# A change to a kernel

A Trainium2 kernel in raw Bass. Each change is traced through the code before it is run; then its result is given, and at the end why.

## The inputs

From the reference program:

~~~python
D_MODEL = 1024
BATCH = 1
SEQ = 512
DEPTH = 1
SSM_WIDTH = D_MODEL // 2
SSM_GROUP = 16
SSM_GROUPS = SSM_WIDTH // SSM_GROUP
SSM_STATE = 64
DT_MIN = 1e-3
DT_MAX = 1e-1
MLA_HEADS = 8
MLA_NOPE = 64
MLA_ROPE = 32
MLA_V = 64
MLA_Q_LORA = 384
MLA_KV_LORA = 256
ROPE_THETA = 10000.0
Q_BLOCK = 128
N_BRANCHES = 2
IN_SPLITS = [SSM_WIDTH,
             SSM_WIDTH + MLA_Q_LORA,
             SSM_WIDTH + MLA_Q_LORA + MLA_KV_LORA,
             SSM_WIDTH + MLA_Q_LORA + MLA_KV_LORA + MLA_ROPE]
IN_WIDTH = SSM_WIDTH + MLA_Q_LORA + MLA_KV_LORA + MLA_ROPE + N_BRANCHES * D_MODEL
MEM_TOKENS = 256
MEM_HEADS = 4
MEM_HEAD_DIM = D_MODEL // MEM_HEADS
PEER_HEADS = 8
PEER_N_KEYS = 128
PEER_EXPERTS = PEER_N_KEYS * PEER_N_KEYS
PEER_KEY_DIM = 256
PEER_HALF = PEER_KEY_DIM // 2
PEER_TOPK = 16
PEER_TOKEN_BLOCK = 128
NORM_EPS = 1e-6
kernel_name = "hybrid_s5_mla_peer_encoder"
~~~

The reference program's inputs, by name, type and shape:

~~~text
x: float32 [1, 512, 1024]
mem: float32 [1, 256, 1024]
positions: int32 [1, 512]
g_mix: float32 [1, 1024]
w_in: float32 [1, 1024, 3232]
b_gate: float32 [1, 2048]
ssm_lam_re: float32 [1, 2, 32, 64]
ssm_lam_im: float32 [1, 2, 32, 64]
ssm_log_dt: float32 [1, 2, 32]
ssm_b_re: float32 [1, 2, 32, 64, 16]
ssm_b_im: float32 [1, 2, 32, 64, 16]
ssm_c_re: float32 [1, 2, 32, 16, 64]
ssm_c_im: float32 [1, 2, 32, 16, 64]
ssm_d: float32 [1, 512]
w_ssm_glu: float32 [1, 512, 2048]
g_q_lora: float32 [1, 384]
w_uq: float32 [1, 384, 768]
g_kv_lora: float32 [1, 256]
w_ukv: float32 [1, 256, 1024]
w_mla_o: float32 [1, 512, 1024]
w_out: float32 [1, 1024, 1024]
g_mem_q: float32 [1, 1024]
g_mem_kv: float32 [1, 1024]
w_mem_q: float32 [1, 1024, 1024]
w_mem_kv: float32 [1, 1024, 2048]
w_mem_o: float32 [1, 1024, 1024]
g_peer: float32 [1, 1024]
w_peer_q: float32 [1, 1024, 2048]
peer_sub_keys: float32 [1, 8, 2, 128, 128]
peer_u: float32 [1, 16384, 1024]
peer_v: float32 [1, 16384, 1024]
g_final: float32 [1024]
~~~

## The kernel

This version passes the check below. Parts that the changes do not touch are left out, as marked.

~~~python
import math
from contextlib import ExitStack
import numpy as np
import concourse.bass as bass
import concourse.mybir as mybir
F32 = mybir.dt.float32
I32 = mybir.dt.int32
U32 = mybir.dt.uint32
ALU = mybir.AluOpType
ACT = mybir.ActivationFunctionType
AX = mybir.AxisListType
P = 128
T, D = 512, 1024
NT, KD = T // P, D // P
EPS = 1e-6
SW, G, CG, NS = 512, 32, 16, 64
# ... lines 17 to 19 left out
GB = 8
NB = G // GB
NH, NOPE, ROPE, HV = 8, 64, 32, 64
QL, KVL = 384, 256
QD = NOPE + ROPE
MT, MH, MD = 256, 4, 256
PH, NK, KH, TOPK = 8, 128, 128, 16
NHS = 2 * PH
NG = NT * PH
VEC = {}
# ... lines 30 to 32 left out
    VEC[_n] = (_at, _w)
    _at += _w
NVEC = _at
# ... lines 36 to 47 left out
URING, VRING = 8, TOPK
DRING = 8
def host_constants():
# ... lines 51 to 57 left out
    c[cos_rows, C_ROPE + 2] = math.pi / 2
# ... lines 59 to 106 stand in the diff
    s = [(("u", 0), ("u", 3)), (("u", 1), ("u", 3)),
         (("c", 0), ("cq", 1)), (("c", 1), ("ckv", 0)), (("c", 2), ("kr",)),
         (("ukv",), ("K", NH - 1))]
# ... lines 110 to 117 stand in the diff
    s.append((("pq", 0), ("pT", KD - 1)))
# ... lines 119 to 121 left out
def encoder_layer(nc, x, mem, positions, g_mix, w_in, b_gate, ssm_lam_re, ssm_lam_im, ssm_log_dt,
# ... lines 123 to 126 left out
    with ctx:
# ... lines 128 to 135 left out
        vecrow = sb("vecrow", NVEC, P)
        vec = sb("vec", P, NVEC)
        stat = sb("stat", P, 104)
        H = sb("H", P, NT, D)
        XN = sb("XN", P, NT * D)
        FT = sb("FT", P, KD, T)
        slabs = sb("slabs", P, SLOTS * SLAB)
        R = sb("R", P, 28416)
        xn = XN[:, :].rearrange("p (t d) -> p t d", t=NT)
        def reg(lo, *shape, base=R, parts=P):
            n = int(np.prod(shape))
            v = base[0:parts, lo:lo + n]
            names = "abcd"[:len(shape)]
            if len(shape) > 1:
                v = v.rearrange(f"p ({' '.join(names)}) -> p {' '.join(names)}",
                                **dict(zip(names, shape)))
            return v
        Hf = H[:, :, :].rearrange("p t d -> p (t d)")
        U = reg(0, G, M)
        cqT, ckvT = reg(2048, 3, T), reg(3584, 2, T)
        VB = [reg(4608, GB, CH, CG), reg(5632, GB, CH, CG)]
        bb = [reg(6656, G, CG), reg(7168, G, CG)]
# ... lines 158 to 169 left out
        Craw = [reg(18688, NB, P), reg(19200, NB, P)]
        sm = reg(23296, 96, G)
        krT = reg(26368, T)
        mask = reg(26880, M)
        negC = reg(26944, G, CG)
        parrow = [reg(27456 + 128 * i, P, parts=G) for i in range(4)]
        drow = reg(27968, P, parts=G)
        dtrow = reg(28096, 2, parts=G)
# ... lines 178 to 185 left out
        V = reg(7680, NT, NH * HV)
        OT = reg(9728, 4, T)
# ... lines 188 to 192 left out
        Pm = [reg(16384, T), reg(16896, T)]
        PT = [reg(17408, NT, T), reg(19456, NT, T)]
# ... lines 195 to 205 stand in the diff
        PTm = [reg(16896, 2, T), reg(17920, 2, T)]
# ... lines 207 to 212 left out
        gprow = reg(23040, D)
# ... lines 214 to 233 left out
        junk = reg(17408, D)
# ... lines 235 to 240 left out
        d_cst, d_vec, d_par, d_x, d_ssm = [sem(n) for n in ("d_cst", "d_vec", "d_par", "d_x", "d_ssm")]
        d_res, d_wuq, d_pos, d_mem, d_key = [sem(n) for n in ("d_res", "d_wuq", "d_pos", "d_mem", "d_key")]
        d_grow, d_out, d_within = sem("d_grow"), sem("d_out"), sem("d_within")
        c_dve, c_act, c_pool, c_loop = [sem(n) for n in ("c_dve", "c_act", "c_pool", "c_loop")]
        sq_done, var_done, std_done, xn_done = [sem(n) for n in ("sq_done", "var_done", "std_done", "xn_done")]
# ... lines 246 to 249 left out
        lat_sq, lat_var, lat_std, lat_done = [sem(n) for n in ("lat_sq", "lat_var", "lat_std", "lat_done")]
        rope_arg, rope_sin, kr_done, qk_done = [sem(n) for n in ("rope_arg", "rope_sin", "kr_done", "qk_done")]
        negmax, p_done = sem("negmax"), sem("p_done")
        sig_done, mix_done = sem("sig_done"), sem("mix_done")
# ... lines 254 to 272 left out
        def await_full(eng, key):
            b, n = place[key]
            eng.wait_ge(filled[b], n + 1)
            return ps[b]
        def empty(key):
            return drained[place[key][0]]
        def await_drained(eng, key):
            b, n = place[key]
            eng.wait_ge(drained[b], n + 1)
        plan = slab_plan()
        slab_no = {k: i for i, (k, _) in enumerate(plan)}
        def slab(key, *shape):
            s = (slab_no[key] % SLOTS) * SLAB
            n = int(np.prod(shape))
            return slabs[:, s:s + n].rearrange("p (k n) -> p k n", k=shape[0])
        def slab_parts(key):
# ... lines 289 to 294 left out
            if kind == "c":
# ... lines 296 to 299 left out
                for i in range(2):
                    at = 128 + 64 * i
# ... lines 302 to 307 left out
            if kind == "mix":
                lo = P * key[1]
# ... lines 310 to 313 left out
            if kind == "gates":
                lo = SW + QL + KVL + ROPE + 128 * key[1]
# ... lines 316 to 318 left out
            w, lo = {"out": (w_out, 0), "mk": (w_mem_kv, 0), "mv": (w_mem_kv, D), "mq": (w_mem_q, 0),
# ... lines 320 to 323 left out
        for n, (key, _) in enumerate(plan):
            had[n % SLOTS] += 16 * len(slab_parts(key))
            slab_need.append(had[n % SLOTS])
        def await_slab(pe, key):
            n = slab_no[key]
            pe.wait_ge(slab_in[n % SLOTS], slab_need[n])
# ... lines 330 to 333 left out
        @block.sync
# ... lines 335 to 350 stand in the diff
                    b, k = place[plan[n - SLOTS][1]]
                    sp.wait_ge(filled[b], k + 1)
                for dst, src in slab_parts(key):
# ... lines 354 to 367 stand in the diff
                if q:
                    await_full(sp, ("Y", q - 1))
# ... lines 370 to 373 left out
            await_full(sp, ("Y", NB - 1))
            for k in range(3):
                src = w_uq[P * k:P * k + P, :].rearrange("p (h n) -> p h n", h=NH)
                sp.dma_start(wuq[:, k, :, 0:QD], src).then_inc(d_wuq, 16)
                sp.dma_start(wuq[:, k, :, QD:QD + 16], src[:, :, NOPE + 16:QD]).then_inc(d_wuq, 16)
                sp.dma_start(wuq[:, k, :, QD + 16:P], src[:, :, NOPE:NOPE + 16]).then_inc(d_wuq, 16)
# ... lines 380 to 391 stand in the diff
            with sp.Fori(1, PH) as h:
                sp.wait_ge(q_filled, h * 2)
                sp.dma_start(qw, w_peer_q[:, bass.ds(h * 256, 256)].rearrange("(k p) n -> p k n", p=P)).then_inc(qw_in, 16)
            for t in range(NT):
                sp.wait_ge(final_done, t + 1)
                sp.dma_start(out[0, P * t:P * t + P, :], xn[:, t, :]).then_inc(d_out, 16)
# ... lines 398 to 403 stand in the diff
        def _(act):
            own = [0]
            def settle(ins):
                own[0] += 1
                ins.then_inc(c_act, 1)
# ... lines 409 to 433 stand in the diff
                settle(act.activation(parrow[2][:, 64 * d:64 * d + 64],
# ... lines 435 to 445 stand in the diff
            act.activation(sm[:, 7:9, :], sm[:, 10:12, :], ACT.Sin).then_inc(trig_done, 1)
# ... lines 447 to 449 left out
            for q in range(G // 4):
                b = await_full(act, ("uT", q))
# ... lines 452 to 465 stand in the diff
                if q:
                    await_full(act, ("D", q - 1, NB - 1))
# ... lines 468 to 482 left out
                for s in range(NB):
                    b = await_full(act, ("D", q, s))
                    copy_out(("D", q, s), lags[:, 2 * s:2 * s + 2, :, :].rearrange("p g l c -> p (g l c)"),
                             b[0:CG, 0:2 * LAGS * CG])
# ... lines 487 to 492 stand in the diff
                act.activation(yq, yq, ACT.Gelu_apprx_tanh).then_inc(yg_done, 1)
            for m in range(3):
                act.activation(latsq[:, m, :], cqT[:, m, :], ACT.Square).then_inc(lat_sq, 1)
            for m in range(2):
                act.activation(latsq[:, 3 + m, :], ckvT[:, m, :], ACT.Square).then_inc(lat_sq, 1)
            act.wait_ge(s_done, 4 * NB)
# ... lines 499 to 523 left out
            def exponentials(i, key, width, bufs, negs, scale, base, tkey):
# ... lines 525 to 528 left out
                act.activation(bufs[i % 2], b[:, 0:width], ACT.Exp, scale=scale,
# ... lines 530 to 541 stand in the diff
                        if h >= 2:
# ... lines 543 to 551 stand in the diff
                    act.wait_ge(mix_done, i - 1)
                b = await_full(act, ("gate", i))
                act.activation(s[0], b[:, :], ACT.Sigmoid).then_inc(empty(("gate", i)), 1)
                for n, kind in enumerate(("gs", "gm")):
                    b = await_full(act, (kind, i))
# ... lines 557 to 574 stand in the diff
            features("g_mem_q", "hT", FT, T)
# ... lines 576 to 591 stand in the diff
                if not first:
# ... lines 593 to 607 left out
            def head(h, first=False, last=False):
                for t in range(NT):
# ... lines 610 to 617 left out
                    diagonals(g, t, first and t == 0)
# ... lines 619 to 625 stand in the diff
            gate_exponentials(0)
# ... lines 627 to 635 left out
        def _(dve):
            own = [0]
            def step(ins):
                own[0] += 1
                ins.then_inc(c_dve, 1)
                dve.wait_ge(c_dve, own[0])
            def tt(out, a, b, op):
                step(dve.tensor_tensor(out, a, b, op))
# ... lines 644 to 658 stand in the diff
                step(dve.tensor_scalar(n, src, 1.0 / TWO_PI, turn, ALU.mult, ALU.add))
                step(dve.tensor_scalar(n, n, ROUND, -ROUND, ALU.add, ALU.add))
# ... lines 661 to 666 left out
            dve.tensor_copy(vec[:, :], b[:, 0:NVEC]).then_inc(empty(("vec",)), 1)
# ... lines 668 to 670 left out
            dve.tensor_copy(sm[:, 0:4, :].rearrange("p a g -> p (a g)"), b[:, 0:4 * G]).then_inc(empty(("par",)), 1)
# ... lines 672 to 749 left out
            for q in range(NB):
# ... lines 751 to 785 left out
                dve.tensor_tensor(U[:, gs, :], b[:, :].rearrange("p (g m) -> p g m", g=GB), tv4[0],
                                  ALU.add).then_inc(empty(("Y", q)), 1)
                await_drained(dve, ("Y", q))
            for k, (key, n) in enumerate(((("qn",), QL), (("kvn",), KVL))):
                b = await_full(dve, key)
# ... lines 791 to 796 stand in the diff
            step(dve.tensor_scalar(tB, tC, 1.0 / TWO_PI, cst[:, C_ROPE + 1:C_ROPE + 2], ALU.mult, ALU.add))
            step(dve.tensor_scalar(tB, tB, ROUND, -ROUND, ALU.add, ALU.add))
            step(dve.scalar_tensor_tensor(tA, tB, -PI_HI, tC, ALU.mult, ALU.add))
            step(dve.scalar_tensor_tensor(tA, tB, -PI_MID, tA, ALU.mult, ALU.add))
# ... lines 801 to 813 stand in the diff
                step(dve.tensor_tensor(tA[64:96, :], src[64:96, :], TAB[64:96, :], ALU.mult))
                step(dve.tensor_tensor(tB[64:96, :], src[96:128, :], TAB[96:128, :], ALU.mult))
                return [dve.tensor_tensor(d[64:96, :], tA[64:96, :], tB[64:96, :], ALU.add) for d in dsts]
# ... lines 817 to 833 left out
            for i in range(NH * NT + 2):
# ... lines 835 to 840 left out
                if i >= 2:
                    h, qt = divmod(i - 2, NT)
                    if qt % 2 == 0:
                        b = await_full(dve, ("PT", i - 2))
                        if h >= 2:
# ... lines 846 to 851 stand in the diff
                await_drained(dve, ("gate", i))
                dve.tensor_tensor(s[3], b[:, :], s[0], ALU.mult).then_inc(empty(("val", i)), 1)
                await_drained(dve, ("val", i))
                await_drained(dve, ("gs", i))
                tt(s[3], s[3], s[1], ALU.mult)
                b = await_full(dve, ("mla", i))
                await_drained(dve, ("gm", i))
# ... lines 859 to 881 stand in the diff
                                b[:, :].rearrange("p (t n) -> p t n", t=2)).then_inc(empty(("Vm", n)), 1)
            for i in range(MH * NT + 2):
# ... lines 884 to 887 left out
                if i >= 2:
                    h, qt = divmod(i - 2, NT)
                    b = await_full(dve, ("PTm", i - 2))
                    if h >= 2:
# ... lines 892 to 906 stand in the diff
                ins.then_inc(c_loop, 1)
# ... lines 908 to 916 left out
            def scores(h):
                for s in range(2):
                    dve.wait_ge(s_filled, h * 2 + (s + 1))
                    lstep(dve.tensor_copy(SC[:, :, s, :], ps[6 + s][:, :].rearrange("p (t n) -> p t n", t=NT)),
                          apart=True)
                dve.sem_inc(s_copied, 1)
# ... lines 923 to 978 left out
            def final_variance(t):
# ... lines 980 to 991 stand in the diff
            dot_products(0, 0)
# ... lines 993 to 1013 left out
        def _(pe):
            def turn(key, pieces):
                b = take(pe, key)
                for dst, src in pieces(b):
                    n = src.shape[0]
                    last = pe.transpose(dst, src, ident[0:n, 0:n])
                last.then_inc(full(key), 1)
            def product(key, groups):
                b = take(pe, key)
                for dst, terms in groups(b):
                    for n, (lhs, rhs) in enumerate(terms):
                        last = pe.matmul(dst, lhs, rhs, start=(n == 0), stop=(n == len(terms) - 1))
                last.then_inc(full(key), 1)
            def columns(t):
                return slice(P * t, P * t + P)
            pe.wait_ge(d_cst, 16)
            pe.wait_ge(d_vec, 16 * 7)
# ... lines 1031 to 1042 stand in the diff
            await_slab(pe, ("u", 1))
            by_step = [FT[:, k, :].rearrange("p (n q) -> p q n", q=4) for k in range(KD)]
# ... lines 1045 to 1049 left out
            for q in range(4):
                await_drained(pe, ("u", q))
# ... lines 1052 to 1059 stand in the diff
            def block_prep(q):
# ... lines 1061 to 1081 left out
            for q in range(G // 4):
                await_drained(pe, ("uT", q))
# ... lines 1084 to 1089 stand in the diff
                pe.wait_ge(s_done, 4 * (q + 1))
# ... lines 1091 to 1115 left out
            def head_in(h):
                product(("Q", h), lambda b: [(b[:, :], [(wuq[:, k, h, :], cqT[:, k, :]) for k in range(3)])])
                product(("K", h), lambda b: [
                    (b[0:NOPE, :], [(ukv[:, k, P * h:P * h + NOPE], ckvT[:, k, :]) for k in range(2)])])
            head_in(0)
# ... lines 1121 to 1127 stand in the diff
                        pe.wait_ge(qk_done, h + 1)
                        await_drained(pe, ("K", h))
# ... lines 1130 to 1144 stand in the diff
                await_slab(pe, ("mix", i))
# ... lines 1146 to 1148 left out
                await_slab(pe, ("gates", i))
# ... lines 1150 to 1152 left out
                if i == 0:
                    for h in range(NH):
                        await_drained(pe, ("O", h))
# ... lines 1156 to 1170 stand in the diff
            for k in range(KD):
                await_drained(pe, ("mT", k))
            for n in range(4):
                await_slab(pe, ("mk", n))
                w = slab(("mk", n), 8, 256)
# ... lines 1176 to 1181 stand in the diff
                product(("Vm", n), lambda b: [
# ... lines 1183 to 1192 left out
            for m in range(KD):
                await_slab(pe, ("mq", m // 2))
# ... lines 1195 to 1197 left out
            for m in range(KD):
                await_drained(pe, ("Qm", m))
# ... lines 1200 to 1220 stand in the diff
            token_major("mo", OmT)
            pe.wait_ge(xn_done, before[4])
            for k in range(KD):
                turn(("pT", k), lambda b: [(b[:, columns(t)], xn[:, t, columns(k)]) for t in range(NT)])
            for k in range(KD):
                await_drained(pe, ("pT", k))
            def queries(h, s, first=False):
                if first and s == 0:
                    await_slab(pe, ("pq", 0))
                elif s == 0:
                    pe.wait_ge(qw_in, h * 16)
# ... lines 1232 to 1237 stand in the diff
                for t in range(NT):
# ... lines 1239 to 1251 left out
            def head(h, first=False, last=False):
# ... lines 1253 to 1258 stand in the diff
            for b in range(8):
# ... lines 1260 to 1265 stand in the diff
            head(PH - 1, last=True)
        @block.gpsimd
        def _(pool):
            own = [0]
            def step(ins):
                own[0] += 1
                ins.then_inc(c_pool, 1)
                pool.wait_ge(c_pool, own[0])
# ... lines 1274 to 1279 stand in the diff
            for r in range(2):
# ... lines 1281 to 1317 left out
            for q in range(NB):
                if q >= 2:
                    await_full(pool, ("Y", q - 2))
                for half in range(2):
                    lo = GB * q + NB * half
# ... lines 1323 to 1338 left out
            def u_row(g, t, s, first=False):
                if not first or s >= URING:
                    pool.wait_ge(dots, g * TOPK + (s - (URING - 1)))
                gather(Ub[s % URING], peer_u, idx[t], s, ld_u[s % URING])
            def v_row(g, t, s, first=False):
                if not first:
                    pool.wait_ge(v_summed, g * TOPK + (s - (VRING - 1)))
                gather(Vb[s], peer_v, idx[t], s, ld_v[s])
            def head(h, first=False, last=False):
                for t in range(NT):
# ... lines 1349 to 1351 left out
                        pool.wait_ge(idx_ready, g + 2)
# ... lines 1353 to 1363 stand in the diff
                head(h)
# ... lines 1365 to 1385 left out
~~~

## The check

Each version is built for the chip and then run in the instruction-level simulator with its race detector on. The run must end, and the outputs must be finite and agree with the reference within bounds. A version can fail by a data race, a semaphore race, a deadlock, NaN or inf, wrong values, a read of memory that it has not written, or a refusal by the build. The simulator fills memory that was never written with NaN and refuses most reads of bytes that still belong to an earlier tile.

## Change 1, to the kernel above

~~~diff
--- before.py
+++ after.py
@@ -59,48 +59,48 @@
     c[:, C_ROPE + 3] = 1.0
     c[96:112, C_ROPE + 3] = -1.0
     return c
+LATENT_JOBS = [(("cq", 0), 0, 0), (("cq", 1), 0, 128), (("cq", 2), 1, 0),
+               (("ckv", 0), 1, 128), (("ckv", 1), 2, 0), (("kr",), 2, 128)]
 def psum_jobs():
-    j = [("vec",), ("par",), ("C", 0), ("C", 1)]
-    j += [("xT", k) for k in range(KD)]
+    j = [("vec",), ("par",)]
+    j += [("xT", k) for k in range(KD)] + [("C", 0), ("C", 1)]
     j += [("u", q) for q in range(4)]
     j += [("uT", q) for q in range(G // 4)]
-    j += [("cq", m) for m in range(3)] + [("ckv", m) for m in range(2)] + [("kr",)]
     def prep(b):
         return [("bT", b, r, s) for r in range(2) for s in range(2)] + [("D", b, s) for s in range(NB)]
     j += prep(0) + [("X", 0, 0), ("X", 0, 1)]
     for b in range(NB):
         if b + 1 < NB:
-            j += prep(b + 1)
+            j += [key for key, _, _ in LATENT_JOBS[2 * b:2 * b + 2]] + prep(b + 1)
         j += [("Y", b)]
         if b + 1 < NB:
             j += [("X", b + 1, 0), ("X", b + 1, 1)]
     j += [("yt", q) for q in range(G // 4)] + [("yT", f) for f in range(4)] + [("qn",), ("kvn",)]
     j += [("V", kt) for kt in range(NT)] + [("Q", 0), ("K", 0)]
-    for i in range(NH * NT + 2):
+    for i in range(NH * NT + 3):
         h, qt = divmod(i, NT)
         if i < NH * NT:
             j.append(("S", i))
             if qt == 1 and h + 1 < NH:
                 j += [("Q", h + 1), ("K", h + 1)]
-        if i >= 2:
+        if 2 <= i < NH * NT + 2:
             j.append(("PT", i - 2))
-            if (i - 2) % NT == NT - 1:
-                j.append(("O", (i - 2) // NT))
+        if i >= 3 and (i - 3) % NT == NT - 1:
+            j.append(("O", (i - 3) // NT))
     for i in range(KD):
         j += [("val", i), ("gate", i), ("gs", i), ("gm", i), ("mla", i)]
-    j += [("out", n, p) for n in range(4) for p in range(2)]
-    j += [("mT", k) for k in range(KD)]
-    j += [("Km", m) for m in range(4)] + [("Vm", n) for n in range(4)]
-    j += [("keyT", q) for q in range(4)]
+    j += [("mT", k) for k in range(KD)] + [("Km", m) for m in range(4)]
+    j += [("out", n, p) for p in range(2) for n in range(4)]
+    j += [("Vm", n) for n in range(4)] + [("keyT", q) for q in range(4)]
     j += [("hT", k) for k in range(KD)] + [("Qm", m) for m in range(KD)]
-    for i in range(MH * NT + 2):
+    for i in range(MH * NT + 3):
         if i < MH * NT:
             j.append(("Sm", i))
-        if i >= 2:
+        if 2 <= i < MH * NT + 2:
             j.append(("PTm", i - 2))
-            if (i - 2) % NT == NT - 1:
-                j += [("Om", (i - 2) // NT, d) for d in range(2)]
-    j += [("mo", n, p) for n in range(4) for p in range(2)]
+        if i >= 3 and (i - 3) % NT == NT - 1:
+            j += [("Om", (i - 3) // NT, d) for d in range(2)]
+    j += [("mo", n, p) for p in range(2) for n in range(4)]
     j += [("pT", k) for k in range(KD)]
     return j
 def slab_plan():
@@ -110,8 +110,8 @@
     for i in range(KD):
         s.append((("mix", i), ("mla", i)))
         s.append((("gates", i), ("gm", i)))
+    s += [(("mk", n), ("Km", n)) for n in range(4)]
     s += [(("out", n), ("out", n, 1)) for n in range(4)]
-    s += [(("mk", n), ("Km", n)) for n in range(4)]
     s += [(("mv", n), ("Vm", n)) for n in range(4)]
     s += [(("mq", n), ("Qm", 2 * n + 1)) for n in range(4)]
     s += [(("mo", n), ("mo", n, 1)) for n in range(4)]
@@ -195,11 +195,9 @@
         lat = [reg(21504, T), reg(22016, T)]
         latsq = reg(17408, 5, T)
         mixtmp = [[reg(21504 + 512 * (5 * q + i), T) for i in range(5)] for q in range(2)]
-        mixT = XN[:, :].rearrange("p (k t) -> p k t", k=KD)
-        memx = reg(26624 - 2048, 2, D)
-        memT = reg(2048, KD, MT)
-        KmT = reg(4096, KD, MT)
-        Vm = reg(6144, 2, D)
+        mixT = reg(12288, KD, T)
+        memx, memT = reg(4608, 2, D), reg(6656, KD, MT)
+        KmT, Vm = reg(2048, KD, MT), reg(0, 2, D)
         QmT = reg(8192, KD, T)
         OmT = reg(12288, KD, T)
         Pmm = [reg(16384, MT), reg(16640, MT)]
@@ -335,16 +333,6 @@
         def _(sp):
             sp.dma_start(cst[:, :], consts).then_inc(d_cst, 16)
             sp.dma_start(xn, x[0].rearrange("(t p) d -> p t d", p=P)).then_inc(d_x, 16)
-            for name, w in (("g_mix", g_mix), ("g_mem_q", g_mem_q), ("g_mem_kv", g_mem_kv),
-                            ("g_peer", g_peer), ("b_gate", b_gate), ("g_q_lora", g_q_lora),
-                            ("g_kv_lora", g_kv_lora)):
-                lo, n = VEC[name]
-                sp.dma_start(vecrow[lo:lo + n, :], w[0].rearrange("(k p) -> k p", p=P)).then_inc(d_vec, 16)
-            for i, w in enumerate((ssm_lam_re, ssm_lam_im)):
-                sp.dma_start(parrow[i].rearrange("g (d p) -> g d p", d=2),
-                             w[0].rearrange("d g p -> g d p")).then_inc(d_par, 16)
-            sp.dma_start(dtrow, ssm_log_dt[0].rearrange("d g -> g d"), allow_slow_non_contiguous=True).then_inc(d_par, 16)
-            sp.dma_start(drow[:, 0:CG], ssm_d[0].rearrange("(g c) -> g c", g=G)).then_inc(d_par, 16)
             def load_slab(n):
                 key = plan[n][0]
                 if n >= SLOTS:
@@ -354,14 +342,6 @@
                     sp.dma_start(dst, src).then_inc(slab_in[n % SLOTS], 16)
             for n in range(SLOTS):
                 load_slab(n)
-            for r, w in enumerate((ssm_c_re, ssm_c_im)):
-                for d in range(2):
-                    sp.dma_start(Craw[r][:, :, 64 * d:64 * d + 64],
-                                 w[0, d].rearrange("(b g) c p -> (g c) b p", b=NB)).then_inc(d_ssm, 16)
-            for r, w in enumerate((ssm_b_re, ssm_b_im)):
-                for d in range(2):
-                    sp.dma_start(bb[r][64 * d:64 * d + 64, :, :],
-                                 w[0, d].rearrange("g p c -> p g c")).then_inc(d_ssm, 16)
             load_slab(SLOTS)
             for q in range(NB):
                 await_drained(sp, ("D", q, NB - 1))
@@ -380,12 +360,14 @@
             sp.dma_start(posb, positions[0].partition_broadcast(P)).then_inc(d_pos, 16)
             sp.dma_start(H[:, :, :], x[0].rearrange("(t p) d -> p t d", p=P)).then_inc(d_res, 16)
             for n in range(SLOTS + 1, len(plan)):
-                if plan[n][0] == ("out", 0):
-                    sp.wait_ge(mix_done, KD)
+                if plan[n][0] == ("gates", 0):
+                    await_full(sp, ("Q", NH - 1))
                     sp.dma_start(memx, mem[0].rearrange("(t p) d -> p t d", p=P)).then_inc(d_mem, 16)
+                if plan[n][0] == ("mix", 1):
+                    await_full(sp, ("O", NH - 1))
                     sp.dma_start(keyraw, peer_sub_keys[0].rearrange("h s n d -> n (h s) d")).then_inc(d_key, 16)
                 if plan[n][0] == ("mq", 0):
-                    await_drained(sp, ("mT", KD - 1))
+                    sp.wait_ge(mix_done, KD)
                     sp.dma_start(gprow, g_peer[0].partition_broadcast(P)).then_inc(d_grow, 16)
                     sp.dma_start(gfrow, g_final.partition_broadcast(P)).then_inc(d_grow, 16)
                 load_slab(n)
@@ -398,6 +380,7 @@
             sp.wait_ge(d_out, 16 * NT)
         NORMS = (NT, 2, NT, NT, NT)
         before = [sum(NORMS[:k]) for k in range(6)]
+        PARTS = [(0, (0, 1, 2, 3)), (1, (0, 1)), (2, (0, 1)), (2, (2, 3)), (3, (0, 1)), (3, (2, 3))]
         def sumsq(k, t):
             return stat[:, 16 * k + t:16 * k + t + 1]
         @block.scalar
@@ -409,25 +392,34 @@
                 act.wait_ge(c_act, own[0])
             def copy_out(key, dst, src, scale=1.0):
                 act.activation(dst, src, ACT.Copy, scale=scale).then_inc(empty(key), 1)
-            def squares(k, src, scratch, before_tile=None):
-                for t in range(NORMS[k]):
-                    if before_tile:
-                        before_tile(t)
+            def squares(part, src, scratch, kind=None):
+                k, tiles = PARTS[part]
+                for t in tiles:
+                    if kind:
+                        for n in range(4):
+                            await_drained(act, (kind, n, t // 2))
                     settle(act.activation(scratch, src[:, t, :], ACT.Square, accum_out=sumsq(k, t)))
                 act.sem_inc(sq_done, 1)
-            def roots(k):
-                act.wait_ge(var_done, k + 1)
-                n = NORMS[k]
-                act.activation(stat[:, 16 * k + 8:16 * k + 8 + n], stat[:, 16 * k + 4:16 * k + 4 + n],
-                               ACT.Sqrt).then_inc(std_done, 1)
+                act.wait_ge(var_done, part + 1)
+                lo, hi = 16 * k + tiles[0], 16 * k + tiles[-1] + 1
+                act.activation(stat[:, 8 + lo:8 + hi], stat[:, 4 + lo:4 + hi], ACT.Sqrt).then_inc(std_done, 1)
             def features(name, key, dst, width):
                 for k in range(KD):
                     b = await_full(act, (key, k))
                     c = VEC[name][0] + k
                     copy_out((key, k), dst[:, k, :], b[:, 0:width], scale=vec[:, c:c + 1])
+            for name, w in (("g_mix", g_mix), ("g_mem_q", g_mem_q), ("g_mem_kv", g_mem_kv),
+                            ("g_peer", g_peer), ("b_gate", b_gate), ("g_q_lora", g_q_lora),
+                            ("g_kv_lora", g_kv_lora)):
+                lo, n = VEC[name]
+                act.dma_start(vecrow[lo:lo + n, :], w[0].rearrange("(k p) -> k p", p=P)).then_inc(d_vec, 16)
+            for i, w in enumerate((ssm_lam_re, ssm_lam_im)):
+                act.dma_start(parrow[i].rearrange("g (d p) -> g d p", d=2),
+                             w[0].rearrange("d g p -> g d p")).then_inc(d_par, 16)
+            act.dma_start(dtrow, ssm_log_dt[0].rearrange("d g -> g d"), allow_slow_non_contiguous=True).then_inc(d_par, 16)
+            act.dma_start(drow[:, 0:CG], ssm_d[0].rearrange("(g c) -> g c", g=G)).then_inc(d_par, 16)
             act.wait_ge(d_x, 16)
             squares(0, xn, FT[:, 0:2, :].rearrange("p k t -> p (k t)"))
-            roots(0)
             act.wait_ge(d_par, 64)
             settle(act.activation(dtrow, dtrow, ACT.Exp))
             for d in range(2):
@@ -435,11 +427,11 @@
                                       dtrow[:, d:d + 1].to_broadcast([G, 64]), ACT.Copy))
             act.activation(parrow[3].rearrange("g (j c) -> g j c", j=CH),
                            drow[:, 0:CG].unsqueeze(1).to_broadcast([G, CH, CG]), ACT.Copy).then_inc(par_rows, 1)
+            await_drained(act, ("vec",))
+            features("g_mix", "xT", FT, T)
             for r in range(2):
                 b = await_full(act, ("C", r))
                 copy_out(("C", r), Cc[r].rearrange("p g c -> p (g c)"), b[:, :])
-            await_drained(act, ("vec",))
-            features("g_mix", "xT", FT, T)
             act.wait_ge(args_done, 1)
             act.activation(sm[:, 6, :], sm[:, 4, :], ACT.Exp).then_inc(trig_done, 1)
             act.activation(sm[:, 12, :], sm[:, 4, :], ACT.Exp, scale=float(CH)).then_inc(trig_done, 1)
@@ -452,14 +444,10 @@
                 src = b[0:64, :].rearrange("p (g m j) -> p g j m", g=4, j=2)
                 settle(act.activation(U[0:64, 4 * q:4 * q + 4, :], src[:, :, 0, :], ACT.Copy))
                 copy_out(("uT", q), U[64:128, 4 * q:4 * q + 4, :], src[:, :, 1, :])
-            for m in range(3):
-                b = await_full(act, ("cq", m))
-                copy_out(("cq", m), cqT[:, m, :], b[:, :])
-            for m in range(2):
-                b = await_full(act, ("ckv", m))
-                copy_out(("ckv", m), ckvT[:, m, :], b[:, :])
-            b = await_full(act, ("kr",))
-            copy_out(("kr",), krT, b[:, :])
+            def latent(key):
+                dst = krT if key == ("kr",) else (cqT if key[0] == "cq" else ckvT)[:, key[1], :]
+                b = await_full(act, key)
+                copy_out(key, dst, b[:, :])
             def block_prep(q):
                 act.wait_ge(w_done, q + 1)
                 act.wait_ge(zeros_set, 1)
@@ -487,6 +475,8 @@
             block_prep(0)
             for q in range(NB):
                 if q + 1 < NB:
+                    for key, _, _ in LATENT_JOBS[2 * q:2 * q + 2]:
+                        latent(key)
                     block_prep(q + 1)
                 await_drained(act, ("Y", q))
                 yq = U[:, GB * q:GB * q + GB, :]
@@ -530,12 +520,12 @@
                                bias=stat[:, base + i % 4:base + i % 4 + 1],
                                accum_out=stat[:, base + 4 + i % 4:base + 5 + i % 4]).then_inc(empty((key, i)), 1)
             head_in(0)
-            for i in range(NH * NT + 2):
+            for i in range(NH * NT + 3):
                 if i < NH * NT:
                     exponentials(i, "S", T, Pm, negmax, QD ** -0.5, 80, "PT")
                     if i % NT == 1 and i // NT + 1 < NH:
                         head_in(i // NT + 1)
-                if i >= 2:
+                if 2 <= i < NH * NT + 2:
                     h, qt = divmod(i - 2, NT)
                     if qt % 2:
                         b = await_full(act, ("PT", i - 2))
@@ -543,9 +533,12 @@
                             await_full(act, ("O", h - 2))
                         copy_out(("PT", i - 2), PT[h % 2][:, :, P * qt:P * qt + P],
                                  b[:, :].rearrange("p (k q) -> p k q", k=NT))
-                    if qt == NT - 1:
-                        b = await_full(act, ("O", h))
-                        copy_out(("O", h), OT[64 * (h % 2):64 * (h % 2) + 64, h // 2, :], b[0:HV, :])
+                if i >= 3 and (i - 3) % NT == NT - 1:
+                    h = (i - 3) // NT
+                    b = await_full(act, ("O", h))
+                    copy_out(("O", h), OT[64 * (h % 2):64 * (h % 2) + 64, h // 2, :], b[0:HV, :])
+            act.wait_ge(d_mem, 16)
+            squares(1, memx, junk)
             for i in range(KD):
                 s = mixtmp[i % 2]
                 if i >= 2:
@@ -557,18 +550,9 @@
                     c = VEC["b_gate"][0] + KD * n + i
                     act.activation(s[1 + n], b[:, :], ACT.Sigmoid,
                                    bias=vec[:, c:c + 1]).then_inc(empty((kind, i)), 1)
-            act.wait_ge(d_mem, 16)
-            squares(1, memx, junk)
-            roots(1)
-            def stream_tile(kind):
-                def wait(t):
-                    for n in range(4):
-                        await_drained(act, (kind, n, t // 2))
-                return wait
-            squares(2, H, junk, stream_tile("out"))
-            roots(2)
             features("g_mem_kv", "mT", memT, MT)
-            act.wait_ge(mix_done, KD)
+            for part in (2, 3):
+                squares(part, H, junk, "out")
             for q in range(4):
                 b = await_full(act, ("keyT", q))
                 copy_out(("keyT", q), keysT[:, 4 * q:4 * q + 4, :].rearrange("p k n -> p (k n)"), b[:, :])
@@ -576,16 +560,16 @@
             for m in range(KD):
                 b = await_full(act, ("Qm", m))
                 copy_out(("Qm", m), QmT[:, m, :], b[:, :])
-            for i in range(MH * NT + 2):
+            for i in range(MH * NT + 3):
                 if i < MH * NT:
                     exponentials(i, "Sm", MT, Pmm, mnegmax, MD ** -0.5, 92, "PTm")
-                if i >= 2 and (i - 2) % NT == NT - 1:
-                    h = (i - 2) // NT
+                if i >= 3 and (i - 3) % NT == NT - 1:
+                    h = (i - 3) // NT
                     for d in range(2):
                         b = await_full(act, ("Om", h, d))
                         copy_out(("Om", h, d), OmT[:, 2 * h + d, :], b[:, :])
-            squares(3, H, junk, stream_tile("mo"))
-            roots(3)
+            for part in (4, 5):
+                squares(part, H, junk, "mo")
             features("g_peer", "pT", FT, T)
             def queries_out(h, s, first=False):
                 act.wait_ge(q_filled, h * 2 + (s + 1))
@@ -619,7 +603,7 @@
                     if not last or t < NT - 1:
                         gelu_of(g + 1)
             def final_root(t):
-                act.wait_ge(var_done, 5 + t)
+                act.wait_ge(var_done, len(PARTS) + t + 1)
                 act.activation(stat[:, 72 + t:73 + t], stat[:, 68 + t:69 + t], ACT.Sqrt).then_inc(std_done, 1)
             queries_out(0, 0, True)
             queries_out(0, 1, True)
@@ -644,15 +628,15 @@
             def signal(ins, s, n):
                 ins.then_inc(s, 1)
                 dve.wait_ge(s, n)
-            def normalise(k, src, dst):
-                n = NORMS[k]
-                dve.wait_ge(sq_done, k + 1)
-                v = stat[:, 16 * k + 4:16 * k + 4 + n]
-                dve.tensor_scalar(v, stat[:, 16 * k:16 * k + n], 1.0 / D, EPS, ALU.mult, ALU.add).then_inc(var_done, 1)
-                dve.wait_ge(std_done, k + 1)
-                r = stat[:, 16 * k + 12:16 * k + 12 + n]
-                step(dve.reciprocal(r, stat[:, 16 * k + 8:16 * k + 8 + n]))
-                for t in range(n):
+            def normalise(part, src, dst):
+                k, tiles = PARTS[part]
+                lo, hi = 16 * k + tiles[0], 16 * k + tiles[-1] + 1
+                dve.wait_ge(sq_done, part + 1)
+                dve.tensor_scalar(stat[:, 4 + lo:4 + hi], stat[:, lo:hi], 1.0 / D, EPS,
+                                  ALU.mult, ALU.add).then_inc(var_done, 1)
+                dve.wait_ge(std_done, part + 1)
+                step(dve.reciprocal(stat[:, 12 + lo:12 + hi], stat[:, 8 + lo:8 + hi]))
+                for t in tiles:
                     c = stat[:, 16 * k + 12 + t:16 * k + 13 + t]
                     dve.tensor_scalar(dst[:, t, :], src[:, t, :], c, None, ALU.mult).then_inc(xn_done, 1)
             def reduce_turns(src, dst, n, turn=0.0, angle=0.0):
@@ -791,6 +775,13 @@
                 dve.tensor_scalar(lat[k], b[:, :], 1.0 / n, EPS, ALU.mult, ALU.add).then_inc(empty(key), 1)
                 await_drained(dve, key)
                 dve.sem_inc(lat_var, 1)
+            for k, (m0, n, src, name) in enumerate(((0, 3, cqT, "g_q_lora"), (3, 2, ckvT, "g_kv_lora"))):
+                dve.wait_ge(lat_std, k + 1)
+                step(dve.reciprocal(lat[k], lat[k]))
+                for m in range(n):
+                    c = VEC[name][0] + m
+                    signal(dve.scalar_tensor_tensor(src[:, m, :], src[:, m, :], vec[:, c:c + 1], lat[k],
+                                                    ALU.mult, ALU.mult), lat_done, m0 + m + 1)
             dve.wait_ge(d_pos, 16)
             step(dve.tensor_copy(tC, posb))
             step(dve.tensor_scalar(tC, tC, cst[:, C_ROPE:C_ROPE + 1], None, ALU.mult))
@@ -801,13 +792,6 @@
             step(dve.scalar_tensor_tensor(tA, tB, -PI_LO, tA, ALU.mult, ALU.add))
             step(dve.tensor_scalar(tA, tA, cst[:, C_ROPE + 2:C_ROPE + 3], PI_CLAMP, ALU.add, ALU.min))
             signal(dve.tensor_scalar(tA, tA, -PI_CLAMP, None, ALU.max), rope_arg, 1)
-            for k, (m0, n, src, name) in enumerate(((0, 3, cqT, "g_q_lora"), (3, 2, ckvT, "g_kv_lora"))):
-                dve.wait_ge(lat_std, k + 1)
-                step(dve.reciprocal(lat[k], lat[k]))
-                for m in range(n):
-                    c = VEC[name][0] + m
-                    signal(dve.scalar_tensor_tensor(src[:, m, :], src[:, m, :], vec[:, c:c + 1], lat[k],
-                                                    ALU.mult, ALU.mult), lat_done, m0 + m + 1)
             dve.wait_ge(rope_sin, 1)
             step(dve.tensor_scalar(TAB, TAB, cst[:, C_ROPE + 3:C_ROPE + 4], None, ALU.mult))
             def turn(src, dsts):
@@ -846,6 +830,7 @@
                             await_full(dve, ("O", h - 2))
                         dve.tensor_copy(PT[h % 2][:, :, P * qt:P * qt + P],
                                         b[:, :].rearrange("p (k q) -> p k q", k=NT)).then_inc(empty(("PT", i - 2)), 1)
+            normalise(1, memx, memx)
             for i in range(KD):
                 s = mixtmp[i % 2]
                 b = await_full(dve, ("val", i))
@@ -859,23 +844,21 @@
                 dve.tensor_tensor(s[4], b[:, :], s[2], ALU.mult).then_inc(empty(("mla", i)), 1)
                 await_drained(dve, ("mla", i))
                 dve.tensor_tensor(mixT[:, i, :], s[3], s[4], ALU.add).then_inc(mix_done, 1)
-            normalise(1, memx, memx)
-            def residual(kind):
-                for n in range(4):
-                    for p in range(2):
+            def residual(kind, part):
+                for p in range(2):
+                    for n in range(4):
                         b = await_full(dve, (kind, n, p))
                         h = H[:, 2 * p:2 * p + 2, 256 * n:256 * n + 256]
                         dve.tensor_tensor(h, b[:, :].rearrange("p (t n) -> p t n", t=2), h,
                                           ALU.add).then_inc(empty((kind, n, p)), 1)
-            dve.wait_ge(d_res, 16)
-            residual("out")
-            for n in range(4):
-                for p in range(2):
-                    await_drained(dve, ("out", n, p))
-            normalise(2, H, xn)
+                    for n in range(4):
+                        await_drained(dve, (kind, n, p))
+                    normalise(part + p, H, xn)
             for n in range(4):
                 b = await_full(dve, ("Km", n))
                 dve.tensor_copy(KmT[:, 2 * n:2 * n + 2, :].rearrange("p m t -> p (m t)"), b[:, :]).then_inc(empty(("Km", n)), 1)
+            dve.wait_ge(d_res, 16)
+            residual("out", 2)
             for n in range(4):
                 b = await_full(dve, ("Vm", n))
                 dve.tensor_copy(Vm[:, :, 256 * n:256 * n + 256],
@@ -892,15 +875,8 @@
                         await_full(dve, ("Om", h - 2, 1))
                     dve.tensor_copy(PTm[h % 2][:, :, P * qt:P * qt + P],
                                     b[:, 0:MT].rearrange("p (k q) -> p k q", k=2)).then_inc(empty(("PTm", i - 2)), 1)
-            residual("mo")
-            for n in range(4):
-                for p in range(2):
-                    await_drained(dve, ("mo", n, p))
-            normalise(3, H, xn)
+            residual("mo", 4)
             dve.wait_ge(d_grow, 32)
-            await_full(dve, ("pT", KD - 1))
-            for t in range(NT):
-                step(dve.tensor_tensor(xn[:, t, :], xn[:, t, :], gprow, ALU.mult))
             count = [0, 0]
             def lstep(ins, apart=False):
                 count[0] += 1
@@ -980,12 +956,15 @@
                 step(dve.tensor_tensor_reduce(prod, H[:, t, :], H[:, t, :], 1.0, 0.0, ALU.mult, ALU.add, sumsq(4, t)))
                 dve.tensor_scalar(stat[:, 68 + t:69 + t], sumsq(4, t), 1.0 / D, EPS, ALU.mult, ALU.add).then_inc(var_done, 1)
             def final_rows(t):
-                dve.wait_ge(std_done, 5 + t)
+                dve.wait_ge(std_done, len(PARTS) + t + 1)
                 c = stat[:, 76 + t:77 + t]
                 step(dve.reciprocal(c, stat[:, 72 + t:73 + t]))
                 dve.scalar_tensor_tensor(xn[:, t, :], H[:, t, :], c, gfrow, ALU.mult, ALU.mult).then_inc(final_done, 1)
             scores(0)
             topk(0)
+            await_full(dve, ("pT", KD - 1))
+            for t in range(NT):
+                step(dve.tensor_tensor(xn[:, t, :], xn[:, t, :], gprow, ALU.mult))
             gates_of(0, 0)
             topk(1)
             gates_of(1, 1)
@@ -1031,12 +1010,12 @@
             turn(("vec",), lambda b: [(b[:, 0:NVEC], vecrow[:, :])])
             pe.wait_ge(par_rows, 1)
             turn(("par",), lambda b: [(b[:, G * i:G * i + G], parrow[i]) for i in range(4)])
+            for k in range(KD):
+                pe.wait_ge(xn_done, before[1])
+                turn(("xT", k), lambda b: [(b[:, columns(t)], xn[:, t, columns(k)]) for t in range(NT)])
             pe.wait_ge(d_ssm, 16 * 8)
             for r in range(2):
                 turn(("C", r), lambda b: [(b[:, columns(q)], Craw[r][:, q, :]) for q in range(NB)])
-            for k in range(KD):
-                pe.wait_ge(xn_done, before[1])
-                turn(("xT", k), lambda b: [(b[:, columns(t)], xn[:, t, columns(k)]) for t in range(NT)])
             for k in range(KD):
                 await_drained(pe, ("xT", k))
             await_slab(pe, ("u", 0))
@@ -1052,8 +1031,7 @@
             for q in range(G // 4):
                 turn(("uT", q), lambda b: [
                     (b[0:64, columns(g)], ustage[:, 4 * q + g, :, :].rearrange("p q c -> p (q c)")) for g in range(4)])
-            for key, s, at in ((("cq", 0), 0, 0), (("cq", 1), 0, 128), (("cq", 2), 1, 0),
-                               (("ckv", 0), 1, 128), (("ckv", 1), 2, 0), (("kr",), 2, 128)):
+            def latent(key, s, at):
                 await_slab(pe, ("c", s))
                 w = slab(("c", s), 8, 256)
                 product(key, lambda b: [(b[:, :], [(w[:, k, at:at + 128], FT[:, k, :]) for k in range(KD)])])
@@ -1084,6 +1062,8 @@
             chunk_inputs(0)
             for q in range(NB):
                 if q + 1 < NB:
+                    for entry in LATENT_JOBS[2 * q:2 * q + 2]:
+                        latent(*entry)
                     block_prep(q + 1)
                 pe.wait_ge(d_within, 16 * CH * (q + 1))
                 pe.wait_ge(w_done, q + 1)
@@ -1121,7 +1101,7 @@
             for kt in range(NT):
                 await_drained(pe, ("V", kt))
             pe.wait_ge(kr_done, 2)
-            for i in range(NH * NT + 2):
+            for i in range(NH * NT + 3):
                 h, qt = divmod(i, NT)
                 if i < NH * NT:
                     if qt == 0:
@@ -1130,15 +1110,15 @@
                     product(("S", i), lambda b: [(b[:, :], [(QT[h % 2][0:QD, columns(qt)], KT[h % 2][0:QD, :])])])
                     if qt == 1 and h + 1 < NH:
                         head_in(h + 1)
-                if i >= 2:
+                if 2 <= i < NH * NT + 2:
                     pe.wait_ge(p_done, i - 1)
                     turn(("PT", i - 2), lambda b: [(b[:, columns(k)], Pm[i % 2][:, columns(k)]) for k in range(NT)])
-                    if (i - 2) % NT == NT - 1:
-                        g = (i - 2) // NT
-                        for n in range(NT):
-                            await_drained(pe, ("PT", NT * g + n))
-                        product(("O", g), lambda b: [
-                            (b[0:HV, :], [(V[:, k, HV * g:HV * g + HV], PT[g % 2][:, k, :]) for k in range(NT)])])
+                if i >= 3 and (i - 3) % NT == NT - 1:
+                    g = (i - 3) // NT
+                    for n in range(NT):
+                        await_drained(pe, ("PT", NT * g + n))
+                    product(("O", g), lambda b: [
+                        (b[0:HV, :], [(V[:, k, HV * g:HV * g + HV], PT[g % 2][:, k, :]) for k in range(NT)])])
             for f in range(4):
                 await_drained(pe, ("yT", f))
             for i in range(KD):
@@ -1156,15 +1136,13 @@
                 product(("mla", i), lambda b: [
                     (b[:, :], [(w[:, k, columns(2)], OT[:, k, :]) for k in range(4)])])
             def token_major(kind, src):
-                for n in range(4):
-                    await_slab(pe, (kind, n))
-                    w = slab((kind, n), 8, 256)
-                    for p in range(2):
+                for p in range(2):
+                    for n in range(4):
+                        await_slab(pe, (kind, n))
+                        w = slab((kind, n), 8, 256)
                         product((kind, n, p), lambda b: [
                             (b[:, 256 * t:256 * t + 256],
                              [(src[:, k, columns(2 * p + t)], w[:, k, :]) for k in range(KD)]) for t in range(2)])
-            pe.wait_ge(mix_done, KD)
-            token_major("out", mixT)
             pe.wait_ge(xn_done, before[2])
             for k in range(KD):
                 turn(("mT", k), lambda b: [(b[:, columns(t)], memx[:, t, columns(k)]) for t in range(2)])
@@ -1176,6 +1154,8 @@
                 product(("Km", n), lambda b: [
                     (b[:, 256 * m:256 * m + 256], [(w[:, k, columns(m)], memT[:, k, :]) for k in range(KD)])
                     for m in range(2)])
+            pe.wait_ge(mix_done, KD)
+            token_major("out", mixT)
             for n in range(4):
                 await_slab(pe, ("mv", n))
                 w = slab(("mv", n), 8, 256)
@@ -1200,21 +1180,21 @@
             for n in range(4):
                 await_drained(pe, ("Km", n))
                 await_drained(pe, ("Vm", n))
-            for i in range(MH * NT + 2):
+            for i in range(MH * NT + 3):
                 h, qt = divmod(i, NT)
                 if i < MH * NT:
                     product(("Sm", i), lambda b: [
                         (b[:, 0:MT], [(QmT[:, 2 * h + d, columns(qt)], KmT[:, 2 * h + d, :]) for d in range(2)])])
-                if i >= 2:
+                if 2 <= i < MH * NT + 2:
                     pe.wait_ge(mp_done, i - 1)
                     turn(("PTm", i - 2), lambda b: [(b[:, columns(k)], Pmm[i % 2][:, columns(k)]) for k in range(2)])
-                    if (i - 2) % NT == NT - 1:
-                        g = (i - 2) // NT
-                        for n in range(NT):
-                            await_drained(pe, ("PTm", NT * g + n))
-                        for d in range(2):
-                            product(("Om", g, d), lambda b: [
-                                (b[:, :], [(Vm[:, k, columns(2 * g + d)], PTm[g % 2][:, k, :]) for k in range(2)])])
+                if i >= 3 and (i - 3) % NT == NT - 1:
+                    g = (i - 3) // NT
+                    for n in range(NT):
+                        await_drained(pe, ("PTm", NT * g + n))
+                    for d in range(2):
+                        product(("Om", g, d), lambda b: [
+                            (b[:, :], [(Vm[:, k, columns(2 * g + d)], PTm[g % 2][:, k, :]) for k in range(2)])])
             for h in range(MH):
                 for d in range(2):
                     await_drained(pe, ("Om", h, d))
@@ -1232,6 +1212,7 @@
                 for k in range(KD):
                     ins = pe.matmul(ps[4 + s][:, :], qw[:, k, columns(s)], FT[:, k, :], start=(k == 0), stop=(k == KD - 1))
                 ins.then_inc(q_filled, 1)
+            def scores(h, s, first=False):
                 pe.wait_ge(q_copied, h * 2 + (s + 1))
                 if not first:
                     pe.wait_ge(s_copied, h)
@@ -1253,6 +1234,7 @@
                 for t in range(NT):
                     if t < 2 and not last:
                         queries(h + 1, t)
+                        scores(h + 1, t)
                     group(h * NT + t, t, taken=not first or t >= 2)
             for q in range(4):
                 await_drained(pe, ("keyT", q))
@@ -1260,6 +1242,8 @@
                 pe.wait_ge(drained[b], uses[b])
             queries(0, 0, first=True)
             queries(0, 1, first=True)
+            scores(0, 0, first=True)
+            scores(0, 1, first=True)
             head(0, first=True)
             with pe.Fori(1, PH - 1) as h:
                 head(h)
@@ -1274,6 +1258,14 @@
             def tt(out, a, b, op):
                 step(pool.tensor_tensor(out, a, b, op))
             pool.memset(ones[:, :], 1.0).then_inc(ones_set, 1)
+            for r, w in enumerate((ssm_c_re, ssm_c_im)):
+                for d in range(2):
+                    pool.dma_start(Craw[r][:, :, 64 * d:64 * d + 64],
+                                 w[0, d].rearrange("(b g) c p -> (g c) b p", b=NB)).then_inc(d_ssm, 16)
+            for r, w in enumerate((ssm_b_re, ssm_b_im)):
+                for d in range(2):
+                    pool.dma_start(bb[r][64 * d:64 * d + 64, :, :],
+                                 w[0, d].rearrange("g p c -> p g c")).then_inc(d_ssm, 16)
             step(pool.memset(mask, 1.0))
             step(pool.memset(mask[0:64, 0:1], 0.0))
             step(pool.memset(mask[64:128, M - 1:M], 0.0))
@@ -1353,11 +1345,16 @@
                     for s in range(TOPK):
                         if more:
                             u_row(g + 1, (t + 1) % NT, s)
-                        v_row(g, t, s, first and t == 0)
+                        if not first or t:
+                            v_row(g, t, s)
             await_drained(pool, ("pT", KD - 1))
             await_full(pool, ("mo", 3, 1))
             pool.wait_ge(idx_ready, 1)
-            for s in range(TOPK):
+            for s in range(URING):
+                u_row(0, 0, s, first=True)
+            for s in range(VRING):
+                v_row(0, 0, s, first=True)
+            for s in range(URING, TOPK):
                 u_row(0, 0, s, first=True)
             head(0, first=True)
             with pool.Fori(1, PH - 1) as h:
~~~

### Trace

1. Hunks in order.
- `psum_jobs`: C after xT; latents spread over the blocks; O/Om one trip later; mT and Km before out; p outer in out/mo.
- `slab_plan`: mk before out.
- Regions: mixT to R 12288..16384, memx 4608..6656, memT 6656..8704, KmT 2048..4096, Vm 0..2048.
- SP: small loads move to ACT and Pool; d_mem, d_key, d_grow get new waits.
- ACT: `squares` by PARTS, roots folded in; latents in the block loop; memory norm before the mix.
- DVE: same norms; latent scaling before rope arguments; gprow multiply after `topk(0)`.
- PE: matching orders; `scores` split from `queries`.
- Pool: C/B loads; first V rows issued in the prologue.

2. Does PE's order match the jobs? PE: vec, par, xT 0..7, C 0..1, u, uT; the list agrees. Latents: `LATENT_JOBS[2 * q:2 * q + 2]` for q=0,1,2 gives entries 0-1, 2-3, 4-5, so all six, each before `block_prep(q + 1)`; ACT uses the same slice. The orders agree.

3. Is slab c2 loaded when PE asks for it at q=2? Plan indices: u0=0, u1=1, c0=2, c1=3, c2=4, ukv=5. SP loads 0..SLOTS before its block loop. The value of SLOTS is left out. The old code computed all latents before `block_prep`, while SP waits for `("D", q, NB - 1)` before loading SLOTS+1, so passing required SLOTS ≥ 4. c2 is therefore issued before the loop, gated at most by an earlier u job.

4. Four out slabs must now be resident together, since p is outer. With SLOTS ≥ 4 they occupy distinct slots. If SLOTS is 4, out0..3 replace mk0..3, released by Km, which PE now does first; mv0 waits for ("out",0,1), reached without mv. mo0..3 replace mq0..3 in the same way. No cycle.

5. O delay. O(g) runs at i=4g+6: 6, 10, ..., 34; the range ends at 34, so O7 is included. At i=6 PE does S6, PT4, then waits PT0..3 drained; ACT copied PT3 at i=5, DVE copied PT2 at its i=4. PT[0] is overwritten by head 2 at i=10 behind `await_full(..., ("O", h - 2))`, and O0 was issued at i=6. ACT at i=6 runs its exponentials first, then awaits O0. At i=34 only O7 remains. Om is the same: i=6, 10, 14, 18, with range end 18.

6. Reuse of latent copies by ACT: `lat_sq` Square reads cqT that ACT wrote with no settle. The last latents, ckv1 and kr, are followed by eight prep(3) jobs. The bank assignment is left out; if eight banks rotate, D(3,2) and D(3,3) take those two banks after a drain wait, and ACT awaits them full in block_prep. Earlier latents are farther back. The order looks carried.

7. memx at 4608..6656 was VB during the blocks. In attention, 4608..7680 is exactly wuq's size, 3·8·128=3072, ending where V starts; its definition is left out. SP does `await_full(sp, ("Q", NH - 1))` before the load, so wuq's last reader has finished. VB is older than wuq.

8. memT 6656..8704 overlaps V's 7680..9728. ACT writes it on mT full, behind all O products in PE order. KmT overlaps cqT and ckvT: K7 and V are finished by Km. QmT starts at 8192, overlapping memT's last 512: ACT writes QmT only on Qm full, and Vm precedes Qm on PE, whose matmuls complete in program order (the TensorE page of the Trainium skill). Vm at 0..2048 is written on Vm full, after every mix product, so U and anything read by the mix there is dead.

9. mixT at 12288..16384: is something live there while mix i+1 runs? OT ends at 11776. The definitions between OT and Pm (lines 188-192) are left out. Attention's QT/KT and rope buffers are consumed before O7. The y operand of the mix has no printed address; 0..2048 is free once U is transposed, but that remains unseen. mixT is read by out, and OmT, in the same place, is written after Qm. Nothing printed conflicts.

10. keyraw now loads on O7 full, while mixtmp 21504..26624 is in use. Its address is left out. The old `act.wait_ge(mix_done, KD)` before keyT is removed; ACT now awaits ("out", n, 0) drained before keysT, and PE issues out after `pe.wait_ge(mix_done, KD)`, so that order survives. gprow, 23040..24064 inside mixtmp, waits for `mix_done, KD` in SP.

11. Norm semaphores. Parts are 0..5, so sq_done, var_done and std_done reach 6; the final uses `len(PARTS) + t + 1` = 7..10 on both sides. xn_done totals: 4, 6, 8, 10, 12, 14, so before[2]=6 and before[4]=14 still hold. Columns for part 3: lo=34, hi=36, var 38..40, std 42..44, reciprocal 46..48, and c=48-4+t=44+t=46 for t=2. Correct. Part 1: ACT waits d_mem, squares, then var_done 2; DVE reaches `normalise(1, ...)` after its attention loop, needing nothing later from ACT. junk at 17408 covers PT[0], read by O6, which ACT has awaited.

12. Residual p=0: DVE drains out (n,0), then waits sq_done 3; ACT finishes mT features first, which PE supplies before out. Meanwhile PE can fill out p=1 until banks run out; DVE's progress depends only on ACT squares. XN is written while mixT is elsewhere.

13. DVE now waits lat_std before signalling rope_arg. If ACT took the Sin ahead of the Sqrt, this would be a cycle. ACT's lines 499-523 are left out, so nothing printed shows that order. It stays open without a finding.

14. Moved DMAs: each of d_vec and d_par now comes from ACT only, d_ssm from Pool only; totals 7, 4, 8 times 16 are unchanged. No cast or transpose is involved, so the queues are legal. ACT issues its loads before `act.wait_ge(d_x, 16)`; no wait precedes them.

15. Peer. `scores(h, s)` waits q_copied, raised by queries_out on ACT; both queries go first, into ps[4] and ps[5]. Pool: 8 U rows, 16 V rows, then U rows 8..15 on dots ≥ s-7 (1 at s=8). `if not first or t` skips only group 0, already issued. V rows now land earlier, after mo full and idx_ready 1; Vb's address is left out. The gprow multiply precedes `gates_of` and so `dot_products`, and awaits pT full.

16. Weighing: counts, slots and job orders agree everywhere printed. The riskiest new access is the memx load over 4608..6656, closed by `await_full(sp, ("Q", NH - 1))`; the open points are the hidden addresses and ACT's Sqrt/Sin order. The forecast is a pass.

Verdict before the run: it passes the check (chance of passing: 75 in 100).

### Result

The version passed the check.

## Why change 1 passed

A near version failed with a data race:

~~~text
RaceCondition: Single-core race (core 0)
WRITE(XN) without proper synchronization with prior op READ(XN) which is PE instruction #1171, but this WRITE is only synchronized with PE instructions through #1154.
Prior Instruction I-6600 :  PE Matmult wait:S[drained5]>=29 out=[dt.float32@bank5_set:[[512, 128], [1, 256]]] in=[dt.float32@slabs_set+4096:[[10240, 128], [1, 256]], dt.float32@XN_set+256:[[4096, 128], [1, 128]]] start_tensor_calc=True stop_tensor_calc=False tile_size=(128, 128) tile_position=(0, 0) 
[cut]
~~~

From that version to this one:

~~~diff
--- before.py
+++ after.py
@@ -196,5 +196,5 @@
         latsq = reg(17408, 5, T)
         mixtmp = [[reg(21504 + 512 * (5 * q + i), T) for i in range(5)] for q in range(2)]
-        mixT = XN[:, :].rearrange("p (k t) -> p k t", k=KD)
+        mixT = reg(12288, KD, T)
         memx, memT = reg(4608, 2, D), reg(6656, KD, MT)
         KmT, Vm = reg(2048, KD, MT), reg(0, 2, D)
~~~

The easiest place to break is the reordering of `out`. `token_major` now runs `for p in range(2)` outside `for n in range(4)`, and `residual` calls `normalise(part + p, H, xn)` after each half. After p=0 the DVE therefore writes token tiles 0 and 1 of XN, having seen only the four `("out", n, 0)` jobs full and drained. The PE may still be multiplying p=1, whose `src[:, k, columns(2 * p + t)]` reads mixT. Part 2's semaphores come from ACT and add no wait on p=1.

`mixT = reg(12288, KD, T)` keeps this right: mixT occupies R 12288..16384, so those reads no longer touch XN.

The near version differs only in that line, with mixT a view of XN. Its message names a PE read at `XN_set+256` with 128 columns, start True and stop False: k=0, `columns(2)`, which is p=1, t=0. The write was ordered only through PE #1154, the read being #1171. The message cuts off the writer; likely it is the DVE `tensor_scalar` of `normalise(2, H, xn)`. The rule, that an unordered write after a read of the same bytes is a race, comes from the message.

The original kernel also kept mixT in XN. It was protected by awaiting all eight `("out", n, p)` drains before `normalise(2, H, xn)`.

On a chip. No chip run of this version is shown, and a pass in the simulator leaves that open.

The trace in hindsight. Step 12 touches the deciding risk in one clause, "XN is written while mixT is elsewhere", but never follows the p=1 reads. Step 16 instead names the memx load as riskiest, so the pass was reached with the central hazard only brushed.

Step 15's "both queries go first" holds only for the prologue; in `head`, `queries(h + 1, t)` is followed directly by `scores(h + 1, t)`. The other recounted numbers hold.

Steps 3, 4, 6, 7, 9, 10, 13 and 15 lean on left-out lines, among them SLOTS, the bank assignment, wuq, the definitions between OT and Pm, the y operand, keyraw, the Sqrt/Sin order and Vb. The pass settles in the simulator that none of these gave a race or a deadlock. The message's slabs row of 10240 likely means five slots, if SLAB is 2048.

To carry over. When a norm is split so that half of a result is normalised while the matmul for the other half still runs, check whether the norm's destination shares memory with that matmul's operand, since waits on the first half do not cover the second half's reads.
